# A change to a kernel

A Trainium2 kernel in Tile. Each change is traced through the code before it is run; then its result is given, and at the end why.

## The inputs

From the reference program:

~~~python
D_MODEL = 1024
BATCH = 1
SEQ = 512
DEPTH = 1
CHUNK = 64
LEFT_CHUNKS = 8
BAND = LEFT_CHUNKS + 1
N_HEADS = 16
HEAD_DIM = 64
D_ATTN = N_HEADS * HEAD_DIM
MAX_REL = 128
D_RNN = D_MODEL
N_RG_BLOCKS = 16
RG_BLOCK = D_RNN // N_RG_BLOCKS
CONV_W = 4
RG_C = 8.0
D_FF = ((8 * D_MODEL // 3 + 255) // 256) * 256
IN_COLS = 3 * D_ATTN + 2 * D_RNN + 2 * D_MODEL
EPS = 1e-6
NEG_INF = -1e30
kernel_name = "hybrid_chunked_attn_rglru_gated_block"
_drawn_inputs = setup_inputs
def setup_inputs(seed: int = 0) -> dict:
    key = jax.random.key(seed)
    ks = jax.random.split(key, 20)
    L = DEPTH
    def nrm(k, shape, fan_in):
        return jax.random.normal(k, shape, jnp.float32) * (fan_in ** -0.5)
    x = jax.random.normal(ks[0], (BATCH, SEQ, D_MODEL), jnp.float32)
    norm_mix_g = 1.0 + 0.05 * jax.random.normal(ks[1], (L, D_MODEL), jnp.float32)
    w_in = nrm(ks[2], (L, D_MODEL, IN_COLS), D_MODEL)
    b_merge = 0.01 * jax.random.normal(ks[3], (L, 2 * D_MODEL), jnp.float32)
    rel_table = 0.5 * jax.random.normal(ks[4], (L, N_HEADS, 2 * MAX_REL + 1), jnp.float32)
    w_attn_out = nrm(ks[5], (L, D_ATTN, D_MODEL), D_ATTN)
    conv_w = nrm(ks[6], (L, CONV_W, D_RNN), CONV_W)
    conv_b = 0.01 * jax.random.normal(ks[7], (L, D_RNN), jnp.float32)
    w_rg_r = nrm(ks[8], (L, N_RG_BLOCKS, RG_BLOCK, RG_BLOCK), RG_BLOCK)
    b_rg_r = 0.01 * jax.random.normal(ks[9], (L, D_RNN), jnp.float32)
    w_rg_i = nrm(ks[10], (L, N_RG_BLOCKS, RG_BLOCK, RG_BLOCK), RG_BLOCK)
    b_rg_i = 0.01 * jax.random.normal(ks[11], (L, D_RNN), jnp.float32)
    u = jax.random.uniform(ks[12], (L, D_RNN), jnp.float32, 0.9, 0.999)
    a0 = u ** (1.0 / RG_C)
    rg_lambda = jnp.log(a0) - jnp.log1p(-a0)
    w_rnn_out = nrm(ks[13], (L, D_RNN, D_MODEL), D_RNN)
    w_o = nrm(ks[14], (L, D_MODEL, D_MODEL), D_MODEL)
    norm_ffn_g = 1.0 + 0.05 * jax.random.normal(ks[15], (L, D_MODEL), jnp.float32)
    w_ffn_in = nrm(ks[16], (L, D_MODEL, 2 * D_FF), D_MODEL)
    w_ffn_out = nrm(ks[17], (L, D_FF, D_MODEL), D_FF)
    final_norm_g = 1.0 + 0.05 * jax.random.normal(ks[18], (D_MODEL,), jnp.float32)
    return {"x": x, "norm_mix_g": norm_mix_g, "w_in": w_in, "b_merge": b_merge,
            "rel_table": rel_table, "w_attn_out": w_attn_out, "conv_w": conv_w,
            "conv_b": conv_b, "w_rg_r": w_rg_r, "b_rg_r": b_rg_r, "w_rg_i": w_rg_i,
            "b_rg_i": b_rg_i, "rg_lambda": rg_lambda, "w_rnn_out": w_rnn_out, "w_o": w_o,
            "norm_ffn_g": norm_ffn_g, "w_ffn_in": w_ffn_in, "w_ffn_out": w_ffn_out,
            "final_norm_g": final_norm_g}
def setup_inputs(seed=0):
    import zlib
    import numpy as np
    out = dict(_drawn_inputs(seed))
    spreads = {}
    factors = {'norm_mix_g': 2.9,
     'b_merge': 25.827,
     'conv_b': 3.199,
     'b_rg_r': 38.212,
     'b_rg_i': 34.542,
     'norm_ffn_g': 4.39}
    for name, (base, spread) in spreads.items():
        noise = np.random.default_rng([zlib.crc32(name.encode()), seed]).standard_normal(out[name].shape)
        drawn = base * np.exp(spread * noise) if base else spread * noise
        out[name] = __import__('jax').numpy.asarray(drawn.astype(out[name].dtype))
    for name, factor in factors.items():
        out[name] = (out[name] * factor).astype(out[name].dtype)
    return out
~~~

## The kernel

This version passes the check below. Parts that the changes do not touch are left out, as marked.

~~~python
from contextlib import ExitStack
import concourse.bass as bass
import concourse.tile as tile
from concourse import mybir
from concourse._compat import with_exitstack
from concourse.masks import make_identity
F32 = mybir.dt.float32
F32R = mybir.dt.float32r
AF = mybir.ActivationFunctionType
ALU = mybir.AluOpType
PSUM = bass.MemoryType.PSUM
P = 128
D = 1024
S = 512
KT = D // P
NT = S // P
# ... lines 17 to 21 left out
EPS = 1e-6
# ... lines 23 to 25 left out
C_Q, C_K, C_V, C_XR, C_GR, C_GA, C_GB = (i * D for i in range(7))
# ... lines 27 to 36 left out
def block_kernel(ctx: ExitStack, tc: tile.TileContext, x, norm_mix_g, w_in, b_merge, rel_table,
# ... lines 38 to 41 left out
    def pool_of(name, bufs=1, side="left"):
        return tc.tile_pool(name=name, bufs=bufs, side=side, reuse_waits="tile")
    def opened(name, bufs=1, side="left"):
# ... lines 45 to 48 left out
    cp = ctx.enter_context(pool_of("cp"))
    cp.tile([P, 8], F32, name="cp_fill")
# ... lines 51 to 53 left out
    nm_stack, nm = opened("norm")
    rnn_stack, rnp = opened("rnn", 1, "right")
    qk_stack, qkp = opened("qk", 3, "right")
    z_stack, zp = opened("z", 1, "right")
    rw2_stack, rw2 = opened("rw2", 2, "right")
    ps = ctx.enter_context(tc.tile_pool(name="ps", bufs=2, space=PSUM))
# ... lines 60 to 88 left out
    def plan_qk(pr):
        plan(f"qk{pr}", cols(w_in, C_Q + pr * P, P), cols(w_in, C_K + pr * P, P))
# ... lines 91 to 129 left out
    whole, every = slice(0, CW), slice(0, S)
# ... lines 131 to 136 left out
        at = rows + k * P
        raw = out_raw_home(name) if name[:2] == "fo" else wp.tile([P, n, wide], F32, tag="raw", bufs=3, name=f"raw_{name}_{k}")
        to = 0
# ... lines 140 to 151 left out
        pl, bufs = (out_room[0], 2) if n % 5 in (2, 4) else (wp, 3)
# ... lines 153 to 155 left out
        pl, bufs = (wp, 4) if n % 7 in (1, 2, 3, 4) else (out_room[0], 3)
# ... lines 157 to 180 left out
    def out_add(kind, g, after=None):
        if after is not None:
            cell = cp.tile([P, NT], F32, tag="lsum", bufs=2, name=f"cell_{kind}_{g[0]}")
# ... lines 184 to 186 left out
        tc.keep_in_program_order(pool.dma_start(out=out_t[kind, g[0]][0][:], in_=what, accum_op=ALU.add, max_dma_last_dim=4096))
# ... lines 188 to 221 left out
        return lambda part, k, at=every: hl[:, part, k, at]
# ... lines 223 to 225 left out
        at = kh * S + u * CW
# ... lines 227 to 253 left out
    kept_sums = {(w, n): dr.tile([2, P, D], F32, name=f"{w}_t{n}") for w, n in (("o", 1), ("o", 2), ("f", 1), ("f", 2), ("f", 3))}
    kept_parts = {(w, n): dr.tile([2, P, 2 * D], F32, name=f"{w}_hl{n}") for w, n in (("o", 3), ("o", 4), ("f", 4))}
    def kept_block(dst, w, kh, half, u):
        at = kh * S + u * CW
        sp.dma_start(out=dst, in_={"o": w_o, "f": w_ffn_in}[w][at:at + CW, half * S:half * S + S].rearrange("(k p) e -> p k e", p=P))
    def sums_kept(pl, w, u):
# ... lines 260 to 270 left out
        for n, hi, lo in ((3, tiles[1], tiles[0]), (4, tiles[3], tiles[2])):
# ... lines 272 to 275 left out
            for part, o in enumerate((hi, lo)):
                sp.dma_start(out=kept_parts[w, n][u][:, part * D:(part + 1) * D], in_=f(o).rearrange("p k e -> p (k e)"))
    o_room = []
    def kept_weights(w, kind):
        if (w, kind) == ("f", "t4"):
            hl = [[sums_room.tile([P, 2, S], F32R, tag=f"t{1 + u}{part}", bufs=1, name=f"whl_f_t4_{u}{part}") for part in range(2)]
                  for u in range(2)]
            for u in range(2):
                for part in range(2):
                    ins = sp.dma_start(out=f(hl[u][part][:]).rearrange("p k e -> p (k e)"), in_=kept_parts[w, 4][u][:, part * D:(part + 1) * D])
# ... lines 286 to 288 left out
        pl, bufs = (o_room[0], 2) if w == "o" and kind in ("w11", "t2", "t4") else (wp, 4)
# ... lines 290 to 309 left out
        pl, bufs = (room[0], 1) if f_loads[0] % 4 == 0 and room else (wp, 3)
        raw = pl.tile([P, 2, S], F32, tag="raw", bufs=bufs, name=f"raw_{unit}_{kind}_{kh}{side}{u}")
        at, col = kh * S + u * CW, "gu".index(unit[1]) * DFF + int(unit[2]) * 2 * S + side * wide
        for to, n, of in (((0, 2 * P, P), (2 * P, P, 0)) if by_features(unit) and side else ((0, wide, 0),)):
# ... lines 314 to 382 left out
    def project(o, whl, c, xs, lo=0, hi=S):
        n = len(xs)
        for k in range(n):
            at = slice(c * P, (c + 1) * P)
            mm3(o[:, lo:hi], whl(0, k, at), whl(1, k, at),
                xs[k][:, 0, lo:hi], xs[k][:, 1, lo:hi], k == 0, k == n - 1)
    xt = [nm.tile([P, D], F32, name=f"x{t}") for t in range(NT)]
    for t in range(2):
        sp.dma_start(out=xt[t][:], in_=x[t * P:(t + 1) * P, :])
# ... lines 392 to 396 left out
    gm_r = nm.tile([8, P], F32, name="gm_r")
    act.dma_start(out=gm_r[:], in_=norm_mix_g.rearrange("(t p) -> t p", p=P))
    ident = cp.tile([P, P], F32, name="ident")
    make_identity(nc, ident[:])
    eps_t = cp.tile([P, 1], F32, name="eps_t")
    dve.memset(eps_t[:], EPS)
    warm = cp.tile([P, 1], F32, name="warm")
# ... lines 404 to 406 left out
    for t in range(2, NT):
        sp.dma_start(out=xt[t][:], in_=x[t * P:(t + 1) * P, :])
    load("gr0", 0)
    wrg_raw = nm.tile([P, 8, 2, 64], F32, name="wrg_raw")
# ... lines 411 to 414 left out
    vr = nm.tile([NV, P], F32, name="vr")
    pool.dma_start(out=vr[V_CW:V_CW + 32, :], in_=conv_w.rearrange("w (t p) -> (w t) p", p=P))
    for at, vec, n in ((V_CB, conv_b, 8), (V_BR, b_rg_r, 8), (V_LAM, rg_lambda, 8), (V_BM, b_merge, 16),
                       (V_GF, norm_ffn_g, 8)):
# ... lines 419 to 422 left out
    tab = nm.tile([HEADS, 2 * MAXREL + 1], F32, name="tab")
    act.dma_start(out=tab[:], in_=rel_table)
    def rstd(ssq, name):
        sd = cp.tile([P, 1], F32, tag="sd", bufs=4, name=f"sd_{name}")
        act.activation(sd[:], ssq, AF.Sqrt, bias=eps_t[:], scale=1.0 / D)
        rs = cp.tile([P, 1], F32, tag="rs", bufs=4, name=f"rs_{name}")
        dve.reciprocal(rs[:], sd[:])
        return rs
    def norm_half(pl, src, ssq, g, dst, half, name, whole_of, then=None, between=None, order=(0, 2, 4, 6), banks=None):
        xs = []
        for i in range(2):
            t = 2 * half + i
            rs = rstd(ssq[t], f"{name}{t}")
            xsc = pl.tile([P, D], F32, tag="xs", bufs=2, name=f"xs_{name}{t}")
            dve.tensor_scalar(xsc[:], src[t][:], rs[:, 0:1], None, ALU.mult)
            xs.append(xsc)
        if then:
            act.activation(warm[:], rs[:], then)
        for jp in order:
            if between:
                between(jp)
            pts = (banks(jp) if banks else
                   [ps.tile([P, 256], F32, tag=tag, bufs=2, name=f"pt_{name}{half}_{jp + j}") for j, tag in enumerate("ts")])
            pts = [pt[:, 0:256] for pt in pts]
            for i in range(2):
                for j in range(2):
                    pe.transpose(pts[j][:, i * P:(i + 1) * P], xs[i][:, (jp + j) * P:(jp + j + 1) * P], ident[:])
            parted = dst(jp, 0, half) is not None
            if parted:
                for j in range(2):
                    act.activation(dst(jp + j, 0, half), pts[j], AF.Identity, scale=g[:, jp + j:jp + j + 1])
                for j in range(2):
                    dve.scalar_tensor_tensor(dst(jp + j, 1, half), pts[j], g[:, jp + j:jp + j + 1],
                                             f(dst(jp + j, 0, half)), ALU.mult, ALU.subtract)
            for j in range(2):
                if parted:
                    pool.tensor_add(whole_of(jp + j, half), f(dst(jp + j, 0, half)), f(dst(jp + j, 1, half)))
                else:
                    act.activation(whole_of(jp + j, half), pts[j], AF.Identity, scale=g[:, jp + j:jp + j + 1])
    def features(pl, tag, name):
        t = pl.tile([P, KT, 2, S], F32R, tag=tag, name=name)
        return t, [t[:, k] for k in range(KT)]
    gm_p = ps.tile([P, S], F32, tag="s", bufs=2, name="gm_p")
    pe.transpose(gm_p[:, 0:8], gm_r[:], ident[0:8, 0:8])
    gm = cp.tile([P, 8], F32, name="gm")
    xn_all, xnT = features(xnp, "xn", "xnT")
    vc = cp.tile([P, NV], F32, name="vc")
    hb = cp.tile([P, 32], F32, name="hb")
    gf = vc[:, V_GF:V_GF + 8]
    def vectors():
        vp = ps.tile([P, S], F32, tag="t", bufs=2, name="vp")
        pe.transpose(vp[:, 0:NV], vr[:], ident[0:NV, 0:NV])
        dve.tensor_copy(vc[:], vp[:, 0:NV])
        pool.tensor_scalar(hb[:, 0:16], vc[:, V_BR:V_BR + 16], 0.5, None, ALU.mult)
        pool.tensor_scalar(hb[:, 16:32], vc[:, V_BM:V_BM + 16], 0.5, None, ALU.mult)
    def softplus_neg():
        lam = vc[:, V_LAM:V_LAM + 8]
        al = cp.tile([P, 8], F32, name="sp_al")
        act.activation(al[:], lam, AF.Abs)
        e = cp.tile([P, 8], F32, name="sp_e")
        act.activation(e[:], al[:], AF.Exp, scale=-1.0)
        e2 = cp.tile([P, 8], F32, name="sp_e2")
        dve.tensor_scalar(e2[:], e[:], 2.0, None, ALU.add)
        r = cp.tile([P, 8], F32, name="sp_r")
        dve.reciprocal(r[:], e2[:])
        s = cp.tile([P, 8], F32, name="sp_s")
        pool.tensor_mul(s[:], e[:], r[:])
        s2 = cp.tile([P, 8], F32, name="sp_s2")
        pool.tensor_mul(s2[:], s[:], s[:])
        poly = cp.tile([P, 8], F32, name="sp_p")
        pool.tensor_scalar(poly[:], s2[:], 1.0 / 17, 1.0 / 15, ALU.mult, ALU.add)
        for c in (13, 11, 9, 7, 5, 3):
            pool.tensor_mul(poly[:], poly[:], s2[:])
            pool.tensor_scalar(poly[:], poly[:], 1.0 / c, None, ALU.add)
        pool.tensor_mul(poly[:], poly[:], s2[:])
        pool.tensor_scalar(poly[:], poly[:], 1.0, None, ALU.add)
        pool.tensor_mul(poly[:], poly[:], s[:])
        neg = cp.tile([P, 8], F32, name="sp_n")
        pool.tensor_scalar(neg[:], lam, -1.0, 0.0, ALU.mult, ALU.max)
        pool.tensor_scalar(poly[:], poly[:], 2.0, None, ALU.mult)
        pool.tensor_add(neg[:], poly[:], neg[:])
        sp2 = cp.tile([P, 8], F32, name="sp2")
        pool.tensor_scalar(sp2[:], neg[:], 2.0, None, ALU.mult)
        sp4 = cp.tile([P, 8], F32, name="spm4")
        pool.tensor_scalar(sp4[:], neg[:], -4.0, None, ALU.mult)
        return sp2, sp4
# ... lines 509 to 529 stand in the diff
            act.activation(dst, src, AF.Copy, scale=rs[:, i:i + 1])
# ... lines 531 to 538 stand in the diff
            scaled_rows(half, 1, xs, rs, at)
        return xs, rs
    def scaled_rest(half, xs, rs):
        scaled_rows(half, 0, xs, rs, high)
        scaled_rows(half, 1, xs, rs, high, act)
    def turned(half, xs, jp):
        pts = [ps.tile([P, 256], F32, tag=tag, bufs=2, name=f"pt_mix{half}_{jp}{tag}") for tag in "ts"]
        for i in range(2):
            for j in range(2):
                pe.transpose(pts[j][:, i * P:(i + 1) * P], xs[i][:, (jp + j) * P:(jp + j + 1) * P], ident[:])
        for j in range(2):
            act.activation(part_of(jp + j, 0, half), pts[j][:], AF.Identity, scale=gm[:, jp + j:jp + j + 1])
        for j in range(2):
            dve.scalar_tensor_tensor(part_of(jp + j, 1, half), pts[j][:], gm[:, jp + j:jp + j + 1],
                                     f(part_of(jp + j, 0, half)), ALU.mult, ALU.subtract)
    def part_of(k, part, half):
        return xnT[k][:, part, half * 256:half * 256 + 256]
    def chunk_in_parts(name):
        tiles = [wp.tile([P, 2, 4, CW], F32R, tag="whl", bufs=4, name=f"whl_{name}_{k}") for k in (0, 4)]
        def part(k, n, eng):
            if (name, k - k % 4) not in raws:
                load(name, k - k % 4)
            at = slice(k % 4, k % 4 + n)
            hi, lo, src = tiles[k // 4][:, 0, at], tiles[k // 4][:, 1, at], raws[name, k - k % 4][:, at]
            act.activation(hi, src, AF.Copy)
            eng.tensor_sub(lo, src, f(hi))
            if at.stop == 4:
                raws.pop((name, k - k % 4))
        made.append(lambda part_, k, at: tiles[k // 4][:, part_, k % 4, at])
        return part
    first = {}
    def first_half(name, ks, tied=False):
        for c in range(2):
            if (name, c) not in first:
                first[name, c] = mm_tile(f"po_{name}_{c}")
        for k in ks:
            for c in range(2):
                at = slice(c * P, (c + 1) * P)
                whl = made[index[name]]
                mm3(first[name, c][:, 0:256], whl(0, k, at), whl(1, k, at),
                    xnT[k][:, 0, 0:256], xnT[k][:, 1, 0:256], k == 0, k == KT - 1, tied=tied)
    def first_pair(name, k0):
        for c in range(2):
            if (name, c) not in first:
                first[name, c] = mm_tile(f"po_{name}_{c}")
        for xp, kinds in ((0, (0, 1)), (1, (0,))):
            for k in (k0, k0 + 1):
                for wpart in kinds:
                    for c in range(2):
                        ins = pe.matmul(first[name, c][:, 0:256], made[index[name]](wpart, k, slice(c * P, (c + 1) * P)),
                                        xnT[k][:, xp, 0:256], start=k + xp + wpart == 0, stop=k + xp == KT)
                        tc.keep_in_program_order(ins)
    wrg = rw2.tile([P, 2, 8, P], F32R, bufs=1, name="wrg")
    def gate_weights():
        raw = wrg_raw[:].rearrange("p t a e -> p t (a e)")
        act.activation(wrg[:, 0], raw, AF.Copy)
        pool.tensor_sub(wrg[:, 1], raw, f(wrg[:, 0]))
    with tc.manual_schedule(engines={mybir.EngineType.Activation, mybir.EngineType.DVE, mybir.EngineType.Pool}):
        xs, rs = scaled_first(0)
        xr0 = chunk_in_parts("xr0")
        xr0(0, 2, dve)
        act.copy(gm[:], gm_p[:, 0:8])
        turned(0, xs, 0)
        first_pair("xr0", 0)
        scaled_rest(0, xs, rs)
        xr0(2, 2, dve)
        turned(0, xs, 2)
        first_pair("xr0", 2)
        xr0(4, 2, dve)
        turned(0, xs, 4)
        first_pair("xr0", 4)
        gr0 = chunk_in_parts("gr0")
        xr0(6, 2, dve)
        turned(0, xs, 6)
# ... lines 613 to 620 stand in the diff
        turned(1, xs, 0)
        first_half("gr0", range(7, 8), True)
        turned(1, xs, 2)
        vectors()
        sp2, spm4 = softplus_neg()
        turned(1, xs, 4)
        turned(1, xs, 6)
    ext = nm.tile([HEADS, 640], F32, tag="junk", bufs=1, name="ext")
    ext_d = dr.tile([HEADS, 640], F32, name="ext_d")
    pool.tensor_copy(ext[:, 0:384], tab[:, 256:257].to_broadcast([HEADS, 384]))
    pool.tensor_copy(ext[:, 384:640], tab[:, 255::-1])
    act.dma_start(out=ext_d[:], in_=ext[:])
    def bias_tile(h):
        b = aw.tile([P, S], F32, tag="bias", bufs=2, name=f"bias{h}")
        src = ext_d[h:h + 1, 0:S]
        band = bass.AP(tensor=src.tensor, offset=src.offset, ap=[[1, P], [1, S]])
        sp.dma_start(out=b[:], in_=band)
        pool.memset(b[64:128, 448:512], NEG)
        return b
    nm_stack.close()
    rw_stack, rw = opened("rw", 2)
    ob_stack, obp = opened("ob", 1)
    u_pairs = []
    def conv_in(j, po_xr):
        xc = rw.tile([P, S], F32, tag="xc", name=f"xc{j}")
        tap = vc[:, V_CW + 24 + j:V_CW + 25 + j]
        act.activation(xc[:], po_xr[:], AF.Identity, bias=vc[:, V_CB + j:V_CB + j + 1], scale=tap)
        return xc
    def conv_taps(j, po_xr, xc):
        for d in range(1, 4):
            at = V_CW + 8 * (3 - d) + j
            dve.scalar_tensor_tensor(xc[:, d:S], po_xr[:, 0:S - d], vc[:, at:at + 1], xc[:, d:S], ALU.mult, ALU.add)
    def conv_out(j, xc):
        xch = rw2.tile([P, 2, S], F32R, tag="xch", name=f"xch{j}")
        act.activation(xch[:, 0], xc[:], AF.Copy)
        pool.tensor_sub(xch[:, 1], xc[:], f(xch[:, 0]))
        return xch
    def rnn_conv(j, po_xr):
        xc = conv_in(j, po_xr)
        conv_taps(j, po_xr, xc)
        return xc, conv_out(j, xc)
    def gelu_in(j, po_gr):
        g = rw.tile([P, S], F32, tag="g", name=f"g{j}")
        act.activation(g[:], po_gr[:], AF.Square, scale=(GELU_C * GELU_A) ** 0.5)
        dve.scalar_tensor_tensor(g[:], g[:], GELU_C, po_gr[:], ALU.add, ALU.mult)
        return g
    def gelu_out(g, po_gr):
        act.activation(g[:], g[:], AF.Tanh)
        dve.scalar_tensor_tensor(g[:], g[:], 1.0, po_gr[:], ALU.add, ALU.mult)
    def rnn_gelu(j, po_gr):
        g = gelu_in(j, po_gr)
        gelu_out(g, po_gr)
        return g
    def rnn_gate_products(j, xch, tag):
        pos = [ps.tile([P, S], F32, tag=tag, bufs=4 if tag == "mm" else 2, name=f"rg{j}_{n}") for n in range(2)]
        for n, (wp_, xp) in enumerate(((0, 0), (1, 0), (0, 1))):
            for po, rows in zip(pos, (slice(0, HD), slice(HD, P))):
                ins = pe.matmul(po[:], wrg[rows, wp_, j], xch[rows, xp], start=n == 0, stop=n == 2)
                if j == n == 0:
                    tc.keep_in_program_order(ins)
        return pos
    def rnn_gates(j, xc, pos, g):
        gates = []
        for n in range(2):
            gt = rw.tile([P, S], F32, tag=f"gt{n}", bufs=(2, 3)[n], name=f"gt{j}_{n}")
            for blk, po in enumerate(pos):
                at = (blk + n) % 2 * HD
                act.activation(gt[blk * HD:blk * HD + HD], po[at:at + HD], AF.Tanh,
                               bias=hb[at:at + HD, 8 * n + j:8 * n + j + 1], scale=0.5)
            gates.append(gt)
        tr, ti = gates
        if j % 2 == 0:
            u_pairs.append(rw.tile([P, 2, S], F32, tag="u", bufs=2, name=f"u{j}"))
        u = u_pairs[-1][:, j % 2]
        act.activation(u, tr[:], AF.Tanh, bias=sp2[:, j:j + 1], scale=sp2[:, j:j + 1])
        act.activation(tr[:], tr[:], AF.Exp, bias=spm4[:, j:j + 1], scale=spm4[:, j:j + 1])
        dve.scalar_tensor_tensor(u, tr[:], 1.0, u, ALU.add, ALU.mult)
        a = rw.tile([P, S], F32, tag="a", bufs=3, name=f"a{j}")
        pool.tensor_scalar(a[:], u, -1.0, 1.0, ALU.mult, ALU.add)
        dve.scalar_tensor_tensor(u, u, 2.0, u, ALU.subtract, ALU.mult)
        dve.scalar_tensor_tensor(ti[:], ti[:], 1.0, xc[:], ALU.add, ALU.mult)
        return j, u, a, ti, g
    def rnn_scan(j, u, a, ti, g):
        dve.scalar_tensor_tensor(ti[:], ti[:], 0.5, u, ALU.mult, ALU.mult)
        dve.tensor_tensor_scan(u, a[:], ti[:], 0.0, ALU.mult, ALU.add)
        dve.scalar_tensor_tensor(u, u, 0.5, g[:], ALU.mult, ALU.mult)
# ... lines 707 to 781 left out
    def halves(e):
        own, other = slice(e * HD, e * HD + HD), slice(HD - e * HD, 2 * HD - e * HD)
        return own, other
    qk = {}
    def qk_pool(pr):
        return aw if pr % 2 else qkp
    def q_tile(pr):
        po = mm_tile(f"po_q{pr}")
        project(po, weights(f"qk{pr}"), 0, xnT)
        q = qk_pool(pr).tile([P, 2, S], F32R, tag="qk", bufs=1, name=f"q{pr}")
        for e in range(2):
# ... lines 793 to 795 left out
            dve.scalar_tensor_tensor(blocks(q[other, e]), src, 0.125, blocks(f(q[own, e])), ALU.mult, ALU.subtract)
        qk[pr] = [q]
    def k_tile(pr):
        po = mm_tile(f"po_k{pr}")
        project(po, weights(f"qk{pr}"), 1, xnT)
# ... lines 801 to 808 left out
        qk[pr].append(kk)
# ... lines 810 to 819 left out
    def x_sums():
# ... lines 821 to 832 left out
        add, sub = dve.tensor_add, dve.tensor_sub
        chain(s, (add, x_block(1, 0, 0), x_block(1, 1, 0)), (add, x_block(1, 0, 1)), (add, x_block(1, 1, 1)))
# ... lines 835 to 837 left out
        chain(s3, (sub, x_block(0, 0, 0), x_block(1, 0, 0)), (add, x_block(0, 0, 1)), (sub, x_block(1, 0, 1)))
        chain(s, (sub, x_block(0, 1, 0), s), (add, x_block(0, 1, 1)))
# ... lines 840 to 898 left out
    def scores(h):
        pr, e = divmod(h, 2)
        q, kk = qk[pr]
        bias = bias_tile(h)
        lsum = cp.tile([P, NT], F32, tag="lsum", bufs=2, name=f"l{h}")
        nmax = cp.tile([P, NT], F32, tag="nmax", bufs=2, name=f"m{h}")
        rl = cp.tile([P, NT], F32, tag="rl", bufs=2, name=f"rl{h}")
        prob = [aw2.tile([P, (qb + 1) * P], F32, tag=f"p{qb}", name=f"p{h}_{qb}") for qb in range(NT)]
        low = ps.tile([P, S], F32, tag="s", bufs=2, name=f"s{h}_01")
        scs = [low[:, 0:P], low[:, 256:512], mm_tile(f"s{h}_2"), ps.tile([P, S], F32, tag="s", bufs=2, name=f"s{h}_3")]
        def products(qb):
# ... lines 910 to 912 left out
            if qb == 0:
                pe.matmul(low[:, 0:2 * P], qs, kk[:, :, e, 0:P], start=True, stop=True, skip_group_check=True)
# ... lines 915 to 918 left out
        for qb in range(NT):
# ... lines 920 to 923 left out
            if qb == 0:
                dve.tensor_add(prob[0][:], low[:, 0:P], bias[:, S - P:S])
                src = low[:, P:2 * P]
            dve.tensor_tensor_reduce(prob[qb][:], src, prob[0][:] if qb == 0 else bias[:, S - w:S], -1.0, 3e38, ALU.add, ALU.min, nmax[:, qb:qb + 1])
            act.activation(prob[qb][:], prob[qb][:], AF.Exp, bias=nmax[:, qb:qb + 1], scale=-1.0, accum_out=lsum[:, qb:qb + 1])
        dve.reciprocal(rl[:], lsum[:])
        for qb in range(NT):
            eng = dve if qb == NT - 1 and h % 4 == 1 and h > 1 else pool
            eng.tensor_scalar(prob[qb][:], prob[qb][:], rl[:, qb:qb + 1], 1.0, ALU.mult, ALU.mult)
# ... lines 933 to 977 left out
    for j in range(KT):
# ... lines 979 to 984 left out
        dve.scalar_tensor_tensor(zB[j], zB[j], 1.0, po[:], ALU.add, ALU.mult)
# ... lines 986 to 1004 left out
    low_, high_ = slice(0, 256), slice(256, S)
    for j in range(KT):
        py = mm_tile(f"po_ya{j}")
        project(py, weights(f"ya{j - j % 2}", 2 if j >= 4 else 1), j % 2, aT)
        dve.scalar_tensor_tensor(ta[j], ta[j], 1.0, py[:], ALU.add, ALU.mult)
        dve.tensor_add(ta[j], ta[j], zB[j])
        at = low_ if j < 4 else every
# ... lines 1012 to 1030 left out
    ht = [hp.tile([P, D], F32, name=f"h{t}") for t in range(NT)]
# ... lines 1032 to 1043 left out
    q2 = [cp.tile([P, 2], F32, name=f"hsq2_{t}") for t in range(NT)]
    def o_product(banks, kind, rows, start):
        w = weights(f"o_{kind}", 2)
        src, kh, half = m_rows[rows]
        for a in range(2):
            toks = slice(half * 256 + a * P, half * 256 + (a + 1) * P)
# ... lines 1050 to 1052 left out
    def o_add(banks, half, cc, last=False):
        for a in range(2):
            t = 2 * half + a
            hs = ht[t][:, cc * S:(cc + 1) * S]
            ins = dve.scalar_tensor_tensor(hs, banks[a][:], 0.5, hs, ALU.mult, ALU.add)
            if half == a == cc == 0 and not last:
                tc.keep_in_program_order(ins)
            if last:
                junk = tg_.tile([P, S], F32, tag="tg", name=f"hj{t}_{cc}")
                act.activation(junk[:], hs, AF.Square, accum_out=q2[t][:, cc:cc + 1])
    def o_rows(half):
        for a in range(2):
            t = 2 * half + a
            q = cp.tile([P, 1], F32, tag="ssq", bufs=4, name=f"hsq{t}")
            dve.tensor_reduce(q[:], q2[t][:], mybir.AxisListType.X, ALU.add)
# ... lines 1068 to 1105 left out
    def f_product(banks, unit, kind, start, ahead=1, of=(0, 1), ks=range(4)):
# ... lines 1107 to 1109 left out
        for a in of:
            at = slice(a * P, (a + 1) * P)
            for k in ks:
                mm3(banks[a], src[:, 0, k, at], src[:, 1, k, at], w(0, k), w(1, k), start and k == 0, k == 3, parts=True)
    def f_product_by_features(banks, unit, kind, start, ahead=1):
# ... lines 1115 to 1117 left out
        for c in range(f_side(unit) // P):
            at = slice(c * P, (c + 1) * P)
# ... lines 1120 to 1134 left out
    def gated(unit, half, side, banks, keep=None):
# ... lines 1136 to 1223 left out
    for unit in f_units[1:]:
        n, last = int(unit[2]), unit == f_units[-1]
        product = f_product_by_features if by_features(unit) else f_product
        if by_features(unit) and unit[1] == "g":
            for i in range(8, FT // 2):
                act_tile(i)
            toks = (slice(0, 256), slice(256, S))
# ... lines 1231 to 1237 left out
        after = {"w11": x1[0][:, 0:1], "t1": z1[0][:, 0:1], "t2": x2[0][:, 0:1], "w22": x2[1][:, 0:1]}
# ... lines 1239 to 1270 left out
    osq = [cp.tile([P, 4], F32, name=f"osq{t}") for t in range(NT)]
# ... lines 1272 to 1294 left out
    def out_pair(o, t, i, w, start=False, at=every):
        for c in range(2):
            toks = slice(t * P, (t + 1) * P)
            mm3(o, actT[2 * i + c][0][:, toks], actT[2 * i + c][1][:, toks], w(0, c, at), w(1, c, at),
                start and c == 0, False, parts=True)
    def out_block(o, lhs, which, a, w, k, start, at=every):
        toks = slice(a * P, (a + 1) * P)
        mm3(o, lhs[:, which, 0, toks], lhs[:, which, 1, toks], w(0, k, at), w(1, k, at), start, False, parts=True)
    def h_add(cc, t, po, at=every, less=False):
        hs = ht[t][:, cc * S + at.start:cc * S + at.stop]
        (dve.tensor_sub if less else dve.tensor_add)(hs, *((hs, po) if less else (po, hs)))
    def h_sum(cc, t, po, i, at=every):
        hs = ht[t][:, cc * S + at.start:cc * S + at.stop]
        dve.tensor_add(hs, po, hs)
        junk = tg_.tile([P, S], F32, tag="tg", name=f"oj{t}_{i}")
        act.activation(junk[:, at], hs, AF.Square, accum_out=osq[t][:, i:i + 1])
    scaled = {}
    def h_scale(cc, t, at=every):
        if t not in scaled:
            scaled[t] = ohp[0].tile([P, D], F32, tag="act", bufs=PAIR_TILES, name=f"hg{t}")
        n = slice(cc * S + at.start, cc * S + at.stop)
        dve.tensor_mul(scaled[t][:, n], ht[t][:, n], g_fin[:, n])
    parts = {}
    def out_norm(t, i):
        part = cp.tile([P, 1], F32, tag="part", bufs=5, name=f"part{t}_{i}")
        dve.tensor_scalar(part[:], osq[t][:, i:i + 1], 1.0 / D, parts[t][:, 0:1] if i else EPS, ALU.mult, ALU.add)
        parts[t] = part
    def h_norm(t, i):
        o = scaled[t]
        sd = cp.tile([P, 1], F32, tag="sd", bufs=4, name=f"osd{t}")
        act.activation(sd[:], osq[t][:, i:i + 1], AF.Sqrt, bias=parts[t][:], scale=1.0 / D)
        rs = cp.tile([P, 1], F32, tag="rs", bufs=4, name=f"ors{t}")
        dve.reciprocal(rs[:], sd[:])
        act.activation(o[:, 0:384], o[:, 0:384], AF.Copy, scale=rs[:, 0:1])
        dve.tensor_scalar(o[:, 384:], o[:, 384:], rs[:, 0:1], None, ALU.mult)
# ... lines 1330 to 1336 left out
    with tc.manual_schedule(engines={mybir.EngineType.PE, mybir.EngineType.DVE, mybir.EngineType.Activation}):
# ... lines 1338 to 1417 left out
        if plain[:-2]:
            h_add(1, 3, po[3][:, CW:S], slice(CW, S))
# ... lines 1420 to 1422 left out
        g_fin = acp.tile([P, D], F32, tag="act", bufs=13, name="g_fin")
# ... lines 1424 to 1448 left out
    with tc.manual_schedule(engines={mybir.EngineType.PE, mybir.EngineType.DVE}):
        pieces = [*((t, every) for t in range(3)), (3, slice(0, CW)), (3, slice(CW, S))]
        last = bank("t", "po_last")
        for n, (t, at) in enumerate(pieces):
# ... lines 1453 to 1471 left out
def kernel(**inputs):
# ... lines 1473 to 1483 left out
    args.append(nc.dram_tensor("out_0_dram", (S, D), F32, kind="ExternalOutput").ap())
# ... lines 1485 to 1487 left out
    return r.results[0]["out_0_dram"].reshape(1, S, D)
~~~

## The check

Each version is built for the chip and then run in the instruction-level simulator with its race detector on. The run must end, and the outputs must be finite and agree with the reference within bounds. A version can fail by a data race, a semaphore race, a deadlock, NaN or inf, wrong values, a read of memory that it has not written, or a refusal by the build. The simulator fills memory that was never written with NaN and refuses most reads of bytes that still belong to an earlier tile. Tile gives a tile its slot at its first write; tiles of one tag take their slots in the order in which the code first writes them, while other ready work may be reordered; a deadlock over slots is found when the kernel is built.

## Change 1, to the kernel above

~~~diff
--- before.py
+++ after.py
@@ -509,21 +509,27 @@
     low, high = slice(0, S), slice(S, D)
     def junk_of(pl, tag, bufs, name):
         return pl.tile([P, D], F32, tag=tag, bufs=bufs, name=f"junk_{name}")
-    def rstds(half):
-        q = cp.tile([P, 4], F32, tag="ssq", bufs=4, name=f"ssq{half}")
-        sd = cp.tile([P, 2], F32, tag="sd", bufs=4, name=f"sd_mix{half}")
-        rs = cp.tile([P, 2], F32, tag="rs", bufs=4, name=f"rs_mix{half}")
-        a, b = xt[2 * half], xt[2 * half + 1]
+    def row_sums(half):
+        return (cp.tile([P, 4], F32, tag="ssq", bufs=4, name=f"ssq{half}"),
+                cp.tile([P, 2], F32, tag="sd", bufs=4, name=f"sd_mix{half}"),
+                cp.tile([P, 2], F32, tag="rs", bufs=4, name=f"rs_mix{half}"))
+    def first_sum(half, q, sd, rs):
+        a = xt[2 * half]
         junk = junk_of(nm, "junk", 1, f"a{half}")
         act.activation(junk[:], a[:], AF.Square, accum_out=q[:, 0:1])
         act.activation(sd[:, 0:1], q[:, 0:1], AF.Sqrt, bias=eps_t[:], scale=1.0 / D)
         dve.reciprocal(rs[:, 0:1], sd[:, 0:1])
+    def second_sum(half, q):
+        b = xt[2 * half + 1]
+        junk = junk_of(qkp, "qk", 1, f"c{half}")
+        dve.tensor_tensor_reduce(junk[:, high], b[:, high], b[:, high], 1.0 / D, EPS, ALU.mult, ALU.add, q[:, 2:3])
+    def root_of_second(half, q, sd):
+        b = xt[2 * half + 1]
         junk = junk_of(nm, "junk", 1, f"b{half}")
         act.activation(junk[:, low], b[:, low], AF.Square, accum_out=q[:, 1:2])
-        junk = junk_of(qkp, "qk", 1, f"c{half}")
-        dve.tensor_tensor_reduce(junk[:, high], b[:, high], b[:, high], 1.0 / D, EPS, ALU.mult, ALU.add, q[:, 2:3])
         act.activation(sd[:, 1:2], q[:, 1:2], AF.Sqrt, bias=q[:, 2:3], scale=1.0 / D)
-        return sd, rs
+    def scaled_tiles(half):
+        return [nm.tile([P, D], F32, tag="xs", bufs=2, name=f"xs_mix{2 * half + i}") for i in range(2)]
     def scaled_rows(half, i, xs, rs, at, eng=None):
         dst, src = xs[i][:, at], xt[2 * half + i][:, at]
         if eng is act:
@@ -531,8 +537,11 @@
         else:
             dve.tensor_scalar(dst, src, rs[:, i:i + 1], None, ALU.mult)
     def scaled_first(half):
-        xs = [nm.tile([P, D], F32, tag="xs", bufs=2, name=f"xs_mix{2 * half + i}") for i in range(2)]
-        sd, rs = rstds(half)
+        xs = scaled_tiles(half)
+        q, sd, rs = row_sums(half)
+        first_sum(half, q, sd, rs)
+        second_sum(half, q)
+        root_of_second(half, q, sd)
         scaled_rows(half, 0, xs, rs, low)
         dve.reciprocal(rs[:, 1:2], sd[:, 1:2])
         for at in (slice(0, 256), slice(256, S)):
@@ -613,8 +622,16 @@
         first_pair("xr0", 6)
         gr0(0, 4, dve)
         first_half("gr0", range(0, 4))
+        q, sd, rs = row_sums(1)
+        xs = scaled_tiles(1)
+        first_sum(1, q, sd, rs)
+        second_sum(1, q)
+        scaled_rows(1, 0, xs, rs, low)
         gr0(4, 4, dve)
-        xs, rs = scaled_first(1)
+        root_of_second(1, q, sd)
+        dve.reciprocal(rs[:, 1:2], sd[:, 1:2])
+        for at in (slice(0, 256), slice(256, S)):
+            scaled_rows(1, 1, xs, rs, at)
         gate_weights()
         first_half("gr0", range(4, 7))
         scaled_rest(1, xs, rs)
~~~

### Trace

1. Hunk by hunk.
 - Hunk 1 splits `rstds` into `row_sums` (tags `ssq`, `sd`, `rs` in `cp`, bufs 4), `first_sum` (tag `junk` in `nm`, bufs 1), `second_sum` (tag `qk` in `qkp`, bufs 1) and `root_of_second` (tag `junk` again), and adds `scaled_tiles` (tag `xs` in `nm`, bufs 2). Shapes are the same.
 - Hunk 2 rewrites the head of `scaled_first`. The half-0 order becomes a, c, b where it was a, b, c.
 - Hunk 3 expands `scaled_first(1)` in place. The sums of tile 2, the DVE half-sum of tile 3 and the scaling of tile 2's low half move ahead of `gr0(4, 4, dve)`; the rest stays after it. PSUM tiles and DMA code are untouched. Tile generates the semaphores, and none is written by hand.

2. Does every new name get its value before it is read? `row_sums` returns `(q, sd, rs)`, unpacked in that order in both callers. `first_sum(1, q, sd, rs)` writes `q[:, 0:1]`, `sd[:, 0:1]` and `rs[:, 0:1]`. `second_sum(1, q)` writes `q[:, 2:3]`. `root_of_second(1, q, sd)` writes `q[:, 1:2]`, reads `q[:, 1:2]` and `q[:, 2:3]`, and writes `sd[:, 1:2]`. Then `dve.reciprocal(rs[:, 1:2], sd[:, 1:2])` fills the last cell. Column 3 of `q` is never written and never read. Each read follows a write of the same column.

3. Are the values the same? Tile 2: the sum of squares over 1024 columns goes to q0, `Sqrt` uses scale 1/D and bias `eps_t`, then the reciprocal. Tile 3: `low` is 0 to 512 and goes through ACT to q1. `high` is 512 to 1024 and goes through `tensor_tensor_reduce` with 1/D and EPS to q2, which becomes the bias. The root is therefore of q1/D + q2, as before. In half 0 the c reduction only moves ahead of the b square, and the two write different columns. No number changes.

4. Do the scaled rows cover all of `xs`? For half 1, tile 0 gets `low` from `scaled_rows(1, 0, xs, rs, low)`. Tile 1 gets 0:256 and 256:512 from the loop. `scaled_rest(1, xs, rs)` then writes `high` of tile 0 on DVE and `high` of tile 1 on ACT. All 1024 columns of both tiles are written before `turned(1, xs, 0)`, whose transposes read columns 0 to 255, and before the later turns to column 1023.

5. Is the old `xs` still needed when the name is rebound? The last use of the half-0 list is `turned(0, xs, 6)`, printed above `first_pair("xr0", 6)`. The rebinding stands after `first_half("gr0", range(0, 4))`. `rs` of half 0 is last used in `scaled_rest(0, xs, rs)`. Python passes both as arguments, so no closure picks up the new list early. `q` and `sd` become names of the outer function. The printed helpers that use such names (`rstd`, `q_tile`, `scores`, `o_rows`, `h_norm`) assign their own.

6. Slots of tag `xs`, bufs 2. The first writes run xs_mix0, xs_mix1, xs_mix2, xs_mix3. `scaled_rows(1, 0, xs, rs, low)` is xs_mix2's first write and now stands before the subtraction of `gr0(4, 4, dve)` on DVE. It needs xs_mix0's slot, so the PE transposes of jp = 6 must have finished. Can those depend on a DVE or ACT instruction that now lies behind the waiting one? They read xs_mix0 and xs_mix1 columns 768 to 1023, written by `scaled_rest(0)`, which is earlier. They need slots of tags `t` and `s`, bufs 2, so for jp = 6 the earlier tile is that of jp = 2. Its readers are the `Identity` and the `scalar_tensor_tensor` inside `turned(0, xs, 2)`, also earlier in both queues. Every dependency points backward.

7. Could PE be held in front of those transposes by something that waits on the later `gr0(4, 4, dve)`? PE is not among the engines of the manual schedule, so its ready work may be reordered. In the manual block the matmuls that need chunk rows 4 to 7 of gr0 are `first_half("gr0", range(4, 7))` and `range(7, 8)`, written after the moved block. Of the gr0 chunk, `range(0, 4)` needs only `gr0(0, 4, dve)`, which is before the moved block, and `first_pair("xr0", 6)` needs earlier work as well. Nothing ahead of the jp = 6 transposes waits for the second gr0 half unless a not-yet-ready matmul were put ahead of a ready transpose, and the code order does not do that.

8. Slots of tag `junk`, bufs 1. The first-write order is a0, b0, a1, b1, then `ext`, as before. All four junk writes are ACT `Square` outputs in queue order. a1 waits for b0's release, and b0 has only its own writer. Now `gr0(4, 4, dve)`'s ACT `Copy` lies between a1 and b1. It needs the gr0 raw load and a `whl` slot. Tag `whl` has bufs 4 and the tiles at this point are xr0_0, xr0_4, gr0_0 and gr0_4, so no release inside this block is needed. b1 waits only for a1. This closes with no back edge.

9. Slots of tag `qk` in `qkp`, bufs 1. c0 and then c1 are DVE outputs that nobody reads. c1 waits on c0, which is far earlier on the same queue. The q and k tiles follow later in the code.

10. Queue by queue for half 1. ACT: Square a1, Sqrt sd0, Copy of gr0 hi, Square b1, Sqrt sd1. DVE: reciprocal rs0, reduction c1, scale of xs_mix2 low, gr0 `tensor_sub`, reciprocal rs1, scale of xs_mix3 in two pieces. The cross edges are sd0 to rs0, gr0 hi to sub, c1 to Sqrt sd1, and sd1 to rs1. Is any of them backward? c1 is third from ACT's view but waits only for DVE work behind rs0, and rs0 waits for sd0, which precedes the Copy. The graph is acyclic. For half 0: Square a0, Sqrt, reciprocal, c0, Square b0, Sqrt, again acyclic.

11. The Trainium skill warns that a [P,1] statistic read by the next Vector instruction without a wait can be stale. Here c1 now stands between the rs0 reciprocal and the scale that reads `rs[:, 0:1]`, and rs1 is followed at once by its reader. Both are tile accesses, for which Tile derives the read-after-write wait, so the order does not rest on the queue.

12. Loads. `load("gr0", 4)` is called inside `gr0(4, 4, dve)` when it is absent from `raws`. No other load call in the printed code crosses it, so the order of `raw` tiles stands. The body of `load` is left out. The inputs `xt[2]` and `xt[3]` are loaded above the manual block, and the earlier Square merely waits on that DMA.

13. Operand rules. No new instruction form appears. The reduction's two SBUF inputs are the same slice, hence the same start quadrant. Pool gets no new work and no PSUM operand moves. Tiles per tag are unchanged, so no space sum arises.

14. Weighing. No fault was found. The riskiest new access is the early first write of xs_mix2 into xs_mix0's slot. It is closed by `turned(0, xs, 6)`, whose transposes depend only on work already ahead in all three ordered queues. The remaining risk lies in unprinted lines such as `load` and `mm_tile`. The forecast is a pass.

Verdict before the run: it passes the check (chance of passing: 95 in 100).

### Result

The version passed the check. It also gave the right result on a Trainium2 chip.

## Why change 1 passed

A near version read memory that it had not written, or went out of bounds:

~~~text
RuntimeError: Attempt to read data for sbuf tensor ssq0_187 (id: 28) accessed memory that's uninitialized
~~~

From that version to this one:

~~~diff
--- before.py
+++ after.py
@@ -541,6 +541,6 @@
         q, sd, rs = row_sums(half)
         first_sum(half, q, sd, rs)
+        second_sum(half, q)
         root_of_second(half, q, sd)
-        second_sum(half, q)
         scaled_rows(half, 0, xs, rs, low)
         dve.reciprocal(rs[:, 1:2], sd[:, 1:2])
~~~

The place that the near version breaks is the bias of the second root. `root_of_second` ends with `act.activation(sd[:, 1:2], q[:, 1:2], AF.Sqrt, bias=q[:, 2:3], scale=1.0 / D)`, but column 2 of `q` is written only in `second_sum`, by the `tensor_tensor_reduce` into `q[:, 2:3]`. Tile derives the wait from accesses in the order in which the code issues them, so the writer must be called first.

In this version `scaled_first` has `second_sum(half, q)` before `root_of_second(half, q, sd)`. The inline half-1 code calls `second_sum(1, q)` before `gr0(4, 4, dve)` and `root_of_second(1, q, sd)` after it.

The near version swaps only the two calls in `scaled_first`. With half 0 the `Sqrt` then reads column 2 of `ssq0` with no earlier write to wait for, and the message names that tensor as uninitialized. The message does not print the column; `q[:, 2:3]` is the only one that the swap leaves unwritten at a read.

The deciding rule comes from the code and the message: a value is written before the call that reads it. The early write of `xs_mix2` also holds, since its wait on xs_mix0's readers, the half-0 transposes, points to earlier work. What the near version would do on a chip is not run.

The trace in hindsight. The forecast was right. Steps 2 and 10 decided it: step 2 lists `q[:, 2:3]` as written by `second_sum` and read by `root_of_second`, and step 10 orders half 0 as "c0, Square b0, Sqrt", which is what the near version breaks. Step 14 ranked the `xs_mix0` slot as riskiest, while the near version's run points to the order of two calls; that is a choice of emphasis. No step's conclusion is false, but the "now" in step 11 is wrong: in the old code too the DVE reduction stood between the rs0 reciprocal and the scale that reads `rs[:, 0:1]`. Step 7 rested partly on a guess about how PE work is ordered, and step 12 left the body of `load` open; the result settles both for this build, with no deadlock found.

To carry over. When one function is split into pieces that fill columns of a shared statistics tile, check at every call site that each column's writer is called before the piece that reads it, a bias operand included.
